# A change to a kernel

A Trainium2 kernel in Tile for eight cores. Each change is traced through the code before it is run; then its result is given, and at the end why.

## The inputs

From the reference program:

~~~python
D_MODEL = 2048
BATCH = 1
SEQ = 256
DEPTH = 2
CHUNK = 64
D_MIX = D_MODEL
SSD_HEAD_DIM = 64
SSD_INNER = D_MIX // 2
SSD_HEADS = SSD_INNER // SSD_HEAD_DIM
SSD_GROUPS = 2
SSD_STATE = 128
SSD_CONV = 4
ATT_HEAD_DIM = 64
ATT_HEADS = (D_MIX // 4) // ATT_HEAD_DIM
ATT_KV_HEADS = 2
WINDOW = 128
WIN_CHUNKS = WINDOW // CHUNK
POOL_DIM = D_MIX // 4
POOL_WINDOWS = (2, 4, 8, 16)
POOL_GROUPS = len(POOL_WINDOWS)
POOL_GROUP_DIM = POOL_DIM // POOL_GROUPS
D_FF = 5632
FFN_CONV = 3
EPS = 1e-6
Z_COLS = SSD_INNER
XBC_COLS = SSD_INNER + 2 * SSD_GROUPS * SSD_STATE
DT_COLS = SSD_HEADS
Q_COLS = ATT_HEADS * ATT_HEAD_DIM
KV_COLS = ATT_KV_HEADS * ATT_HEAD_DIM
IN_COLS = Z_COLS + XBC_COLS + DT_COLS + Q_COLS + 2 * KV_COLS + POOL_DIM
MIX_OUT = SSD_INNER + Q_COLS + POOL_DIM
kernel_name = "hybrid_ssd_swa_pool_sandwich"
_drawn_inputs = setup_float32
def setup_float32(seed: int = 0) -> dict:
    key = jax.random.key(0)
    ks = jax.random.split(key, 24)
    f32 = jnp.float32
    nrm = lambda k, shape, sc: jax.random.normal(k, shape, f32) * sc
    dt0 = jnp.exp(jax.random.uniform(ks[5], (DEPTH, SSD_HEADS), f32, np.log(1e-3), np.log(1e-1)))
    return {
        "x": jax.random.normal(ks[0], (BATCH, SEQ, D_MODEL), f32),
        "norm_mix_pre": 1.0 + nrm(ks[1], (DEPTH, D_MODEL), 0.05),
        "w_in": nrm(ks[2], (DEPTH, D_MODEL, IN_COLS), D_MODEL ** -0.5),
        "conv_w": nrm(ks[3], (DEPTH, SSD_CONV, XBC_COLS), SSD_CONV ** -0.5),
        "conv_b": nrm(ks[4], (DEPTH, XBC_COLS), 0.01),
        "dt_bias": dt0 + jnp.log(-jnp.expm1(-dt0)),
        "a_log": jnp.log(jax.random.uniform(ks[6], (DEPTH, SSD_HEADS), f32, 1.0, 16.0)),
        "d_skip": 1.0 + nrm(ks[7], (DEPTH, SSD_HEADS), 0.1),
        "ssd_norm": 1.0 + nrm(ks[8], (DEPTH, SSD_INNER), 0.05),
        "attn_sinks": nrm(ks[9], (DEPTH, ATT_HEADS), 1.0),
        "pool_w": nrm(ks[10], (DEPTH, POOL_GROUPS, POOL_GROUP_DIM, POOL_GROUP_DIM), POOL_GROUP_DIM ** -0.5),
        "pool_scale": 1.0 + nrm(ks[11], (DEPTH, POOL_DIM), 0.1),
        "w_out": nrm(ks[12], (DEPTH, MIX_OUT, D_MODEL), MIX_OUT ** -0.5),
        "norm_mix_post": 1.0 + nrm(ks[13], (DEPTH, D_MODEL), 0.05),
        "norm_ffn_pre": 1.0 + nrm(ks[14], (DEPTH, D_MODEL), 0.05),
        "ffn_up": nrm(ks[15], (DEPTH, D_MODEL, 2 * D_FF), D_MODEL ** -0.5),
        "ffn_conv_w": nrm(ks[16], (DEPTH, FFN_CONV, 2 * D_FF), FFN_CONV ** -0.5),
        "ffn_conv_b": nrm(ks[17], (DEPTH, 2 * D_FF), 0.01),
        "ffn_down": nrm(ks[18], (DEPTH, D_FF, D_MODEL), D_FF ** -0.5),
        "norm_ffn_post": 1.0 + nrm(ks[19], (DEPTH, D_MODEL), 0.05),
    }
def setup_float32(seed=0):
    import zlib
    import numpy as np
    out = dict(_drawn_inputs(seed))
    spreads = {}
    factors = {'conv_b': 4.257, 'attn_sinks': 4.812, 'ffn_conv_b': 4.865}
    for name, (base, spread) in spreads.items():
        noise = np.random.default_rng([zlib.crc32(name.encode()), seed]).standard_normal(out[name].shape)
        drawn = base * np.exp(spread * noise) if base else spread * noise
        out[name] = __import__('jax').numpy.asarray(drawn.astype(out[name].dtype))
    for name, factor in factors.items():
        out[name] = (out[name] * factor).astype(out[name].dtype)
    return out
def setup_inputs():
    return {k: jnp.asarray(v).astype(jnp.bfloat16) for k, v in setup_float32(0).items()}
~~~

## The kernel

This version passes the check below.

~~~python
import numpy as np
import ml_dtypes
import concourse.bass as bass
from concourse import mybir
BF = mybir.dt.bfloat16
F32 = mybir.dt.float32
I32 = mybir.dt.int32
ALU = mybir.AluOpType
ACTF = mybir.ActivationFunctionType
AX = mybir.AxisListType
NC8 = 8
KT = 16
HT = 128
OT = 16
NEG = -1.0e30
EPS = 1e-6
ALL8 = ("core_a", "core_b", "hbm")
def input_shard_spec():
    return {
        "ffn_down": (None, ALL8, None),
        "dt_bias": (None, ALL8),
        "a_log": (None, ALL8),
        "d_skip": (None, ALL8),
        "attn_sinks": (None, ALL8),
        "ssd_norm": (None, ALL8),
        "pool_scale": (None, ALL8),
        "pool_w": (None, ("core_a", "core_b"), None, "hbm"),
    }
def _tables():
    p = np.arange(128)
    ident = np.eye(128, dtype=np.float32)
    tri = (p[:, None] <= p[None, :]).astype(np.float32)
    negm = np.where(p[:, None] <= p[None, :], 0.0, NEG).astype(np.float32)
    cb = np.concatenate([ident, tri, negm], axis=1).astype(ml_dtypes.bfloat16)
    pf = np.zeros((8, 128, 384 + 128), np.float32)
    pb = np.zeros((8, 128, 384), np.float32)
    for c in range(8):
        slope = 2.0 ** (-8.0 * (c + 1) / 8.0)
        for T in range(2):
            q = 128 * T + p[:, None]
            k = np.arange(128 * (T + 1))[None, :]
            dist = np.abs(q - k)
            dc = q // 64 - k // 64
            ok = (dc == 0) | (dc == 1)
            b = np.where(ok, -slope * dist, NEG)
            if T == 0:
                pf[c, :, 0:128] = b
            else:
                pf[c, :, 128:384] = b
        r = np.arange(8)
        pf[c, 0:8, 384:512] = (r // 4 == c // 4)[:, None].astype(np.float32)
        win = (2, 4, 8, 16)[c // 2]
        s = np.arange(256)[:, None]
        t = np.arange(256)[None, :]
        cnt = np.minimum(t + 1, win)
        P = np.where((s <= t) & (s > t - win), 1.0 / cnt, 0.0) - (s == t)
        pb[c, :, 0:128] = P[0:128, 0:128]
        pb[c, :, 128:256] = P[0:128, 128:256]
        pb[c, :, 256:384] = P[128:256, 128:256]
    return cb, np.concatenate([pf.astype(ml_dtypes.bfloat16), pb.astype(ml_dtypes.bfloat16)], axis=2)
def kernel(tc, ins, outs):
    nc = tc.nc
    cb_np, pc_np = _tables()
    cb_d = nc.inline_tensor(cb_np, name="cbd")
    pc_d = nc.inline_tensor(pc_np, name="pcd")
    pid = nc.sync.partition_id()
    pidg = nc.gpsimd.partition_id()
    pida = nc.scalar.partition_id()
    ga = nc.s_assert_within(pida >> 2, 0, 1, skip_runtime_bounds_check_because="partition_id is below 8")
    gg = nc.s_assert_within(pidg >> 2, 0, 1, skip_runtime_bounds_check_because="partition_id is below 8")
    gs = nc.s_assert_within(pid >> 2, 0, 1, skip_runtime_bounds_check_because="partition_id is below 8")
    gh = nc.s_assert_within(pid >> 1, 0, 3, skip_runtime_bounds_check_because="partition_id is below 8")
    V, S, G = nc.vector, nc.scalar, nc.gpsimd
    class Ordered:
        def matmul(self, *a, **k):
            return tc.keep_in_program_order(nc.tensor.matmul(*a, **k))
        def transpose(self, *a, **k):
            return tc.keep_in_program_order(nc.tensor.transpose(*a, **k))
    T_ = Ordered()
    from contextlib import ExitStack
    es = ExitStack()
    with es:
        cpool = es.enter_context(tc.sbuf_pool(name="const", bufs=1))
        wpool = es.enter_context(tc.sbuf_pool(name="wts", bufs=1))
        xp = es.enter_context(tc.sbuf_pool(name="xchg", bufs=1))
        sp = es.enter_context(tc.sbuf_pool(name="work", bufs=2))
        st = es.enter_context(tc.sbuf_pool(name="stat", bufs=2))
        pmm = es.enter_context(tc.psum_pool(name="pmm", bufs=4))
        psm = es.enter_context(tc.psum_pool(name="psm", bufs=4))
        def mm_tile(dt=F32, shape=(128, 512)):
            return pmm.tile(list(shape), dt, name="mm", tag="mm")
        def sm_tile(dt=F32, shape=(128, 512)):
            return psm.tile(list(shape), dt, name="sm", tag="sm")
        rA = [xp.tile([128, 8, KT * OT], BF, name=f"rA{h}") for h in range(2)]
        rG = [xp.tile([128, 8, KT, OT], BF, name=f"rG{h}") for h in range(2)]
        rS = [xp.tile([8, HT], F32, name=f"rS{h}") for h in range(2)]
        hC = [xp.tile([128, KT, HT], BF, name=f"hC{h}") for h in range(2)]
        cc = es.enter_context(tc.collective(
            replica_groups=[list(range(8))],
            shared_outs=[t[:] for t in rA + rG + rS + hC], sems=20))
        S.preload_act_table_set("natural_log_exp_and_others")
        xt = [sp.tile([128, 2048], BF, name=f"xt{h}", tag="send") for h in range(2)]
        xo = sp.tile([2 * OT, 2048], BF, name="xo", tag="so")
        cb = cpool.tile([128, 384], BF, name="cb")
        trif = cpool.tile([128, 128], F32, name="trif")
        identf = cpool.tile([128, 128], F32, name="identf")
        onesf = cpool.tile([128, 128], F32, name="onesf")
        onesb = cpool.tile([128, 128], BF, name="onesb")
        pk = cpool.tile([128, 896], BF, name="pk")
        maskf = cpool.tile([8, 128], F32, name="maskf")
        pf, pb = pk[:, 0:512], pk[:, 512:896]
        rN = cpool.tile([128, 128], BF, name="rN")
        r2 = cpool.tile([64, 128], BF, name="r2")
        rF = sp.tile([8, 1408], BF, name="rF", tag="so")
        srow = cpool.tile([1, 16], BF, name="srow")
        identb, trib, negm = (cb[:, i * 128:(i + 1) * 128] for i in range(3))
        V.memset(onesb[:], 1.0)
        V.memset(onesf[:], 1.0)
        V.memset(r2[32:34, :], 0.0)
        epst = cpool.tile([128, 1], F32, name="epst")
        V.memset(epst[:], EPS)
        nc.sync.dma_start(xt[0][:], ins["x"][0, 0:HT, :])
        DA, DG = nc.scalar.dma_start, G.dma_start
        DA(cb[:], cb_d[:])
        norms = ("norm_mix_pre", "norm_mix_post", "norm_ffn_pre", "norm_ffn_post")
        cw = ins["conv_w"].rearrange("l t c -> (l t) c")
        offs_a = (pida * 128, ga * 128 + 1024, ga * 128 + 1280)
        offs_g = (pidg * 128, gg * 128 + 1024, gg * 128 + 1280)
        def nrow(D, i):
            D(rN[32 * i:32 * i + 32, :], ins[norms[i]].rearrange("l (k p) -> (l k) p", p=128))
        nrow(DA, 0)
        for j in range(3):
            DA(r2[8 * j:8 * j + 8, :], cw[:, bass.ds(offs_a[j], 128)])
        for j in range(3):
            DG(r2[24 + 2 * j:26 + 2 * j, :], ins["conv_b"][:, bass.ds(offs_g[j], 128)])
        for i in range(1, 4):
            nrow(DG, i)
        DG(r2[30:32, :], ins["ssd_norm"][:, :])
        DG(r2[32:34, 64:128], ins["pool_scale"][:, :])
        for i, (nm, n) in enumerate((("dt_bias", 4), ("a_log", 4), ("d_skip", 4), ("attn_sinks", 2))):
            DG(srow[0:1, 4 * i:4 * i + n], ins[nm].rearrange("l h -> (l h)").unsqueeze(0))
        DG(pk[:], pc_d[bass.ds(pidg, 1), :, :].rearrange("o p f -> (o p) f"))
        for h in range(2):
            DG(xo[OT * h:OT * h + OT, :], ins["x"][0, bass.ds(pidg * OT + h * HT, OT), :])
        FFC = ((0, 0, 704), (704, 5632 + 640, 64), (768, 5632, 640))
        fw = ins["ffn_conv_w"].rearrange("l t c -> (l t) c")
        for d0, s0, n in FFC:
            DG(rF[0:6, d0:d0 + n], fw[:, bass.ds(pidg * 704 + s0, n)])
            DG(rF[6:8, d0:d0 + n], ins["ffn_conv_b"][:, bass.ds(pidg * 704 + s0, n)])
        Wl = []
        bulk = []
        def wdma(dst, src, depth):
            i = nc.sync.dma_start(dst, src)
            if depth and len(bulk) >= depth:
                tc.add_manual_dep(i.ins, bulk[-depth], mybir.DependencyInfo(
                    mybir.DependencyClass.Sync, mybir.DependencyReason.DATA), reason="bulk load depth")
            bulk.append(i.ins.name)
        def load_in(l):
            W = {}
            Wl.append(W)
            win = ins["w_in"][l, :, :].rearrange("(k p) c -> p k c", p=128)
            dep = 3 if l else 0
            def col(name, off, n, dst=None, c0=0, parts=4):
                t = dst if dst is not None else wpool.tile([128, KT, n], BF, name=f"w_{name}", tag=f"w_{name}")
                st_ = KT // parts
                for i in range(parts):
                    wdma(t[:, i * st_:(i + 1) * st_, c0:c0 + n], win[:, i * st_:(i + 1) * st_, bass.ds(off, n)], dep)
                return t
            g = gs
            W["x"] = col("x", pid * 128 + 1024, 128)
            if l == 0:
                nc.sync.dma_start(xt[1][:], ins["x"][0, HT:2 * HT, :])
            vud = wpool.tile([128, KT, 194], BF, name="w_vud", tag="w_vud")
            W["B"] = col("B", g * 128 + 2048, 128)
            col("dt", pid * 2 + 2560, 2, dst=vud, c0=192, parts=1)
            W["C"] = col("C", g * 128 + 2304, 128)
            col("v", g * 64 + 3216, 64, dst=vud, c0=0, parts=2)
            col("u", gh * 128 + 3344, 128, dst=vud, c0=64)
            W["vud"] = vud
            W["z"] = col("z", pid * 128, 128)
            qk = wpool.tile([128, KT, 128], BF, name="w_qk", tag="w_qk")
            col("q", pid * 64 + 2576, 64, dst=qk, c0=0, parts=2)
            col("k", g * 64 + 3088, 64, dst=qk, c0=64, parts=2)
            W["qk"] = qk
            pw = wpool.tile([128, 64], BF, name="w_pw", tag="w_pw")
            wdma(pw[:], ins["pool_w"][l, 0, :, :], dep)
            W["pw"] = pw
        def load_o(l):
            W, dep = Wl[l], 3 if l else 4
            wo = [wpool.tile([128, 2048], BF, name=f"w_o{i}", tag=f"w_o{i}") for i in range(2)]
            for i in range(2):
                c = slice(1024 * i, 1024 * i + 1024)
                wdma(wo[1][0:64, c], ins["w_out"][l, bass.ds(pid * 64 + 1024, 64), c], dep)
                wdma(wo[1][64:128, c], ins["w_out"][l, bass.ds(pid * 64 + 1536, 64), c], dep)
            for i in range(2):
                c = slice(1024 * i, 1024 * i + 1024)
                wdma(wo[0][:, c], ins["w_out"][l, bass.ds(pid * 128, 128), c], dep)
            W["o"] = wo
        def load_up(l):
            W, dep = Wl[l], 3 if l else 4
            up = ins["ffn_up"][l, :, :].rearrange("(k p) c -> p k c", p=128)
            u0 = wpool.tile([128, KT, 512], BF, name="w_ua", tag="w_ua")
            u1 = wpool.tile([128, KT, 896], BF, name="w_ub", tag="w_ub")
            for k in range(0, KT, 4):
                for gv in range(2):
                    wdma(u0[:, k:k + 4, 256 * gv:256 * gv + 256], up[:, k:k + 4, bass.ds(pid * 704 + 5632 * gv, 256)], dep)
            for k in range(0, KT, 2):
                wdma(u1[:, k:k + 2, 0:448], up[:, k:k + 2, bass.ds(pid * 704 + 256, 448)], dep)
                if k % 8 == 0:
                    wdma(u1[:, k:k + 8, 448:512], up[:, k:k + 8, bass.ds(pid * 704 + (5632 + 640), 64)], dep)
                wdma(u1[:, k:k + 2, 512:896], up[:, k:k + 2, bass.ds(pid * 704 + (5632 + 256), 384)], dep)
            W["up"] = {}
            for j in range(2):
                W["up"][j], W["up"][6 + j] = (u0, 128 * j), (u0, 256 + 128 * j)
            for j in range(2, 6):
                W["up"][j] = (u1, 128 * (j - 2))
            for j in range(8, 11):
                W["up"][j] = (u1, 512 + 128 * (j - 8))
        def load_dn(l):
            W, dep = Wl[l], 3 if l else 4
            dns = []
            for k in range(6):
                n = 128 if k < 5 else 64
                t = wpool.tile([128, 2048], BF, name=f"w_dn{k}", tag=f"w_dn{k}") if k < 5 else dn5
                for i in range(2):
                    c = slice(1024 * i, 1024 * i + 1024)
                    wdma(t[0:n, c], ins["ffn_down"][l, 128 * k:128 * k + n, c], dep)
                dns.append(t)
            W["dn"] = dns
        dn5 = cpool.tile([128, 2048], BF, name="dn5")
        V.memset(dn5[64:128, :], 0.0)
        act5 = [cpool.tile([128, HT], BF, name=f"act5_{h}") for h in range(2)]
        for h in range(2):
            V.memset(act5[h][64:128, :], 0.0)
        load_in(0)
        load_o(0)
        load_up(0)
        load_dn(0)
        pcN = cpool.tile([128, 128], F32, name="pcN")
        pc2 = cpool.tile([128, 34], F32, name="pc2")
        pcF = cpool.tile([128, 11, 8], F32, name="pcF")
        scf = cpool.tile([128, 16], F32, name="scf")
        nega = cpool.tile([128, 4], F32, name="nega")
        dg = [cpool.tile([128, 12, 128], BF, name=f"diag{l}") for l in range(2)]
        def gcol(nm, l):
            return pcN[:, nm * 32 + l * 16:nm * 32 + l * 16 + 16]
        def make_diag(l):
            for j in range(3):
                for t in range(4):
                    c = 8 * j + 4 * l + t
                    V.tensor_scalar(dg[l][:, 4 * j + t, :], identb, pc2[:, c:c + 1], None, op0=ALU.mult)
        ps = sm_tile(BF, (128, 32))
        T_.transpose(ps[:], rN[0:32, :], identb[0:32, 0:32])
        V.tensor_copy(pcN[:, 0:32], ps[:])
        def params_mix():
            V.tensor_copy(trif[:], trib)
            ps = sm_tile(BF, (128, 34))
            T_.transpose(ps[:], r2[0:34, :], identb[0:34, 0:34])
            V.tensor_copy(pc2[:], ps[:])
            make_diag(0)
            ps = sm_tile(F32, (128, 16))
            T_.matmul(ps[:, 0:14], onesb[0:1, :], srow[0:1, 0:14], start=True, stop=True)
            for hd in range(2):
                T_.matmul(ps[64 * hd:64 * hd + 64, 14:16], onesb[0:1, 0:64],
                          srow[0:1, 8 + hd:12:2], start=True, stop=True)
            V.tensor_copy(scf[:], ps[:])
            S.activation(nega[:], scf[:, 4:8], ACTF.Exp)
        def params_rest():
            tc.keep_in_program_order(V.tensor_copy(maskf[:], pf[0:8, 384:512]))
            ps = sm_tile(BF, (128, 128))
            T_.transpose(ps[:], rN[:], identb)
            V.tensor_copy(pcN[:, 32:128], ps[:, 32:128])
            ps = sm_tile(BF, (128, 11, 8))
            for j in range(11):
                T_.transpose(ps[:, j, :], rF[:, 128 * j:128 * j + 128], identb[0:8, 0:8])
            V.tensor_copy(pcF[:], ps[:])
            make_diag(1)
            ps = sm_tile(BF, (128, KT, 2 * OT))
            for k in range(KT):
                T_.transpose(ps[:, k, :], xo[:, k * 128:(k + 1) * 128], identb[0:2 * OT, 0:2 * OT])
            for h in range(2):
                V.tensor_copy(xres[h][:], ps[:, :, OT * h:OT * h + OT])
        xres = [cpool.tile([128, KT, OT], F32, name=f"xres{h}") for h in range(2)]
        raw = [cpool.tile([128, 3 + 256], BF, name=f"raw{j}") for j in range(3)]
        for j in range(3):
            V.memset(raw[j][:, 0:3], 0.0)
        xbc = [cpool.tile([128, 3, HT], BF, name=f"xbc{h}") for h in range(2)]
        kT = cpool.tile([64, 256], BF, name="kT")
        vu = [cpool.tile([128, 192], BF, name=f"vu{h}") for h in range(2)]
        xdt = [cpool.tile([128, 2, 64], BF, name=f"xdt{h}") for h in range(2)]
        la = [cpool.tile([128, 2], F32, name=f"la{h}") for h in range(2)]
        laB = [cpool.tile([128, 2, 128], F32, name=f"laB{h}") for h in range(2)]
        ncum = [cpool.tile([128, 2], F32, name=f"ncum{h}") for h in range(2)]
        halo = cpool.tile([128, 11, 2], F32, name="halo")
        def rsqrt(ss, shape, scale, name):
            y = st.tile(list(shape), F32, name=f"y_{name}", tag=f"y_{name}")
            S.activation(y[:], ss, ACTF.Ln, scale=scale, bias=epst[0:shape[0], :])
            S.activation(y[:], y[:], ACTF.Exp, scale=-0.5)
            return y
        def bk(ap):
            return ap.unsqueeze(2).to_broadcast([128, KT, OT])
        def bt(ap):
            return ap.unsqueeze(1).to_broadcast([128, KT, OT])
        def col_sum(sq):
            ps = sm_tile(F32, (128, OT))
            for k in range(KT):
                T_.matmul(ps[:], onesb[:], sq[:, k, :], start=(k == 0), stop=(k == KT - 1))
            return ps
        nsem = [0]
        def next_sem():
            s = cc.sems[nsem[0]]
            nsem[0] += 1
            return s
        def a2a(h, src):
            s = next_sem()
            inc = cc.remote_dma_broadcast_einops(rA[h][:], src[:], remote_sem=s, rearrange="R p S f -> S p R f")
            cc.wait_inc(s, inc, acquire=[rA[h][:]])
        def ag(h, src):
            s = next_sem()
            inc = cc.remote_dma_broadcast_einops(rG[h][:], src[:], remote_sem=s, repeat="R p k t -> S p R k t")
            cc.wait_inc(s, inc, acquire=[rG[h][:]])
        def sigmoid(x, shape):
            sg = sp.tile(list(shape), F32, name="sg", tag=f"sg{shape[1]}")
            x_ = x if len(x.shape) == 3 else x.unsqueeze(1)
            S.activation(sg[:], x_, ACTF.Exp, scale=-1.0)
            S.activation(sg[:], sg[:], ACTF.Ln, bias=1.0)
            S.activation(sg[:], sg[:], ACTF.Exp, scale=-1.0)
            return sg
        def mixer(l, h):
            W = Wl[l]
            c0, c1 = HT * h, HT * (h + 1)
            nk = HT * (h + 1)
            sink = scf[:, 12 + l:13 + l]
            def proj(w):
                ps = mm_tile(F32, (128, HT))
                for k in range(KT):
                    if l:
                        T_.matmul(ps[:].rearrange("p (r t) -> p r t", r=8), w[:, k, :], rG[h][:, :, k, :],
                                  start=(k == 0), stop=(k == KT - 1))
                    else:
                        T_.matmul(ps[:], w[:, k, :], hC[h][:, k, :], start=(k == 0), stop=(k == KT - 1))
                return ps
            def ev(o, i_):
                if l == 0:
                    V.tensor_tensor(o, i_, rrow[h][:], op=ALU.mult)
                else:
                    S.activation(o, i_, ACTF.Copy)
            for j, nm in enumerate(("x", "B", "C")):
                ps = proj(W[nm])
                if l and j == 0:
                    for i in range(2):
                        V.tensor_copy(hC[h][:, 8 * i:8 * i + 8, :].rearrange("p k (r t) -> p k r t", r=8),
                                      rG[h][:, :, 8 * i:8 * i + 8, :].rearrange("p r k t -> p k r t"))
                if l == 0 and j == 0:
                    pre2(h)
                ev(raw[j][:, 3 + c0:3 + c1], ps[:])
                if l == 0 and h == 0 and j == 0:
                    params_mix()
                if l == 0 and h == 1 and j == 2:
                    params_rest()
                yield 1.05, 0.0, True, (11.0, 16.0, 20.5)[j] if l == 0 else 0.0
            psv = mm_tile(F32, (128, 194))
            for k in range(KT):
                T_.matmul(psv[:], hC[h][:, k, :], W["vud"][:, k, :], start=(k == 0), stop=(k == KT - 1))
            xb = st.tile([128, 2], F32, name="xb", tag="xb")
            if l == 0:
                V.scalar_tensor_tensor(xb[:], psv[:, 192:194], rcol[h][:], scf[:, 0:2], op0=ALU.mult, op1=ALU.add)
            else:
                V.tensor_tensor(xb[:], psv[:, 192:194], scf[:, 2 * l:2 * l + 2], op=ALU.add)
            ab = st.tile([128, 2], F32, name="ab", tag="ab")
            V.scalar_tensor_tensor(ab[:], xb[:], -1.0, xb[:], op0=ALU.mult, op1=ALU.min)
            e = st.tile([128, 2], F32, name="e", tag="e")
            S.activation(e[:], ab[:], ACTF.Exp)
            S.activation(e[:], e[:], ACTF.Ln, bias=1.0)
            dtv = st.tile([128, 2], F32, name="dtv", tag="dtv")
            V.scalar_tensor_tensor(dtv[:], xb[:], 0.0, e[:], op0=ALU.max, op1=ALU.add)
            V.scalar_tensor_tensor(la[h][:], dtv[:], -1.0, nega[:, 2 * l:2 * l + 2], op0=ALU.mult, op1=ALU.mult)
            V.tensor_copy(laB[h][:], la[h][:].unsqueeze(2).to_broadcast([128, 2, 128]))
            S.activation(vu[h][:], psv[:, 0:192], ACTF.Copy, scale=rcol[h][:] if l == 0 else 1.0)
            yield 1.6, 0.0, False
            xb3 = sp.tile([128, 3, HT], F32, name="xb3", tag="xb3")
            for j in range(3):
                ps = sm_tile(F32, (128, HT))
                for t in range(4):
                    T_.matmul(ps[:], dg[l][:, 4 * j + t, :], raw[j][:, c0 + t:c0 + t + HT], start=(t == 0), stop=(t == 3))
                V.tensor_scalar(xb3[:, j, :], ps[:], pc2[:, 24 + 2 * j + l:25 + 2 * j + l], -40.0, op0=ALU.add, op1=ALU.max)
            sg = sigmoid(xb3[:], (128, 3, HT))
            V.tensor_tensor(xbc[h][:], xb3[:], sg[:], op=ALU.mult)
            xsT, Ct = xbc[h][:, 0, :], xbc[h][:, 2, :]
            yield 0.8, 0.0, True, 23.5 if l == 0 else 0.0
            pz = proj(W["z"])
            zc = sp.tile([128, HT], F32, name="zc", tag="zc")
            if l == 0:
                V.tensor_tensor(zc[:], pz[:], rrow[h][:], op=ALU.mult)
                V.tensor_scalar(zc[:], zc[:], -40.0, None, op0=ALU.max)
            else:
                V.tensor_scalar(zc[:], pz[:], -40.0, None, op0=ALU.max)
            yield 1.05, 0.0, False
            while h and ("ssd", l) not in done:
                yield 0.0, 0.3, False
            pcum = sm_tile(F32, (128, 2))
            if h:
                T_.matmul(pcum[:], onesf[:], la[0][:], start=True, stop=False)
            T_.matmul(pcum[:], trif[:], la[h][:], start=(h == 0), stop=True)
            V.tensor_scalar(ncum[h][:], pcum[:], -1.0, None, op0=ALU.mult)
            prow = sm_tile(F32, (128, 2, 128))
            for hd in range(2):
                if h:
                    T_.matmul(prow[:, hd, :], laB[0][:, hd, :], onesf[:], start=True, stop=False)
                T_.matmul(prow[:, hd, :], laB[h][:, hd, :], trif[:], start=(h == 0), stop=True)
            arg = sp.tile([128, 2, HT], F32, name="arg", tag="arg")
            V.tensor_tensor(arg[:], prow[:], negm.unsqueeze(1).to_broadcast([128, 2, 128]), op=ALU.add)
            decs = []
            for sblk in range(h + 1):
                dec = sp.tile([128, 2, HT], F32, name="dec", tag=f"dec{sblk}")
                src = arg if sblk == h else prow
                for hd in range(2):
                    S.activation(dec[:, hd, :], src[:, hd, :], ACTF.Exp, bias=ncum[sblk][:, hd:hd + 1])
                decs.append(dec)
            pp = sm_tile(F32, (128, HT))
            if h:
                T_.matmul(pp[:], vu[0][:, 64:192], pb[:, 128:256], start=True, stop=False)
                T_.matmul(pp[:], vu[1][:, 64:192], pb[:, 256:384], start=False, stop=True)
            else:
                T_.matmul(pp[:], vu[0][:, 64:192], pb[:, 0:128], start=True, stop=True)
            ppb = sp.tile([128, HT], BF, name="ppb", tag="ppb")
            S.activation(ppb[:], pp[:], ACTF.Copy)
            yield 0.9, 0.0, True, 26.8 if l == 0 else 0.0
            pqk = proj(W["qk"])
            if l == 0 and h == 1:
                load_in(1)
            qT = sp.tile([64, HT], BF, name="qT", tag="qT")
            if l == 0:
                V.tensor_tensor(qT[:], pqk[0:64, :], rrow[h][0:64, :], op=ALU.mult)
                V.tensor_tensor(kT[:, c0:c1], pqk[64:128, :], rrow[h][64:128, :], op=ALU.mult)
            else:
                V.tensor_copy(qT[:], pqk[0:64, :])
                S.activation(kT[:, c0:c1], pqk[64:128, :], ACTF.Copy)
            yield 1.05, 0.0, False
            px = sm_tile(BF, (128, 128))
            T_.transpose(px[:], xsT, identb)
            V.tensor_tensor(xdt[h][:], px[:].rearrange("p (h c) -> p h c", h=2),
                            dtv[:].unsqueeze(2).to_broadcast([128, 2, 64]), op=ALU.mult)
            M = []
            for sblk in range(h + 1):
                pcb = sm_tile(F32, (128, HT))
                T_.matmul(pcb[:], xbc[sblk][:, 1, :], Ct, start=True, stop=True)
                m = sp.tile([128, 2, HT], BF, name=f"M{sblk}", tag=f"M{sblk}")
                V.tensor_tensor(m[:], decs[sblk][:], pcb[:].unsqueeze(1).to_broadcast([128, 2, HT]), op=ALU.mult)
                M.append(m)
            sg = sigmoid(zc[:], (128, 1, HT))
            sz = sp.tile([128, HT], F32, name="sz", tag="sz")
            V.tensor_tensor(sz[:], zc[:], sg[:, 0, :], op=ALU.mult)
            if not h:
                done.add(("ssd", l))
            cat = sp.tile([128, HT], BF, name="cat", tag="cat")
            pS = sm_tile(F32, (128, 256))
            T_.matmul(pS[:, 0:nk], qT[:], kT[:, 0:nk], start=True, stop=True)
            s = sp.tile([128, 256], F32, name="s", tag="s")
            bias = pf[:, 0:128] if h == 0 else pf[:, 128:384]
            V.scalar_tensor_tensor(s[:, 0:nk], pS[:, 0:nk], 0.125, bias, op0=ALU.mult, op1=ALU.add)
            yield 0.4, 0.5, False
            py = sm_tile(F32, (128, HT))
            for hd in range(2):
                for sblk in range(h + 1):
                    T_.matmul(py[64 * hd:64 * hd + 64, :], xdt[sblk][:, hd, :], M[sblk][:, hd, :],
                              start=(sblk == 0), stop=(sblk == h))
            yv = sp.tile([128, HT], F32, name="yv", tag="yv")
            V.scalar_tensor_tensor(yv[:], xsT, scf[:, 14 + l:15 + l], py[:], op0=ALU.mult, op1=ALU.add)
            yg = sp.tile([128, HT], F32, name="yg", tag="yg")
            V.tensor_tensor(yg[:], sz[:], yv[:], op=ALU.mult)
            sq = sp.tile([128, HT], BF, name="sqy", tag="sqy")
            S.activation(sq[:], yg[:], ACTF.Square)
            nm = st.tile([128, 1], F32, name="nm", tag="nm")
            V.tensor_reduce(nm[:], s[:, 0:nk], axis=AX.X, op=ALU.max)
            V.tensor_scalar(nm[:], nm[:], sink, -1.0, op0=ALU.max, op1=ALU.mult)
            den = st.tile([128, 1], F32, name="den", tag="den")
            p = s
            S.activation(p[:, 0:nk], s[:, 0:nk], ACTF.Exp, bias=nm[:], accum_out=den[:])
            es_ = st.tile([128, 1], F32, name="es", tag="es")
            S.activation(es_[:], sink, ACTF.Exp, bias=nm[:])
            pm = sm_tile(F32, (128, HT))
            T_.matmul(pm[64:128, :], W["pw"][:], ppb[:], start=True, stop=True)
            V.tensor_scalar(cat[64:128, :], pm[64:128, :], pc2[64:128, 32 + l:33 + l], None, op0=ALU.mult)
            yield 0.4, 0.8, False
            pss = sm_tile(F32, (1, HT))
            T_.matmul(pss[:], onesb[:, 0:1], sq[:], start=True, stop=True)
            ssr = sp.tile([1, HT], F32, name="ssr", tag="ssr")
            V.tensor_copy(ssr[:], pss[:])
            sem = next_sem()
            inc = cc.remote_dma_broadcast_einops(rS[h][:], ssr[:], remote_sem=sem, repeat="R p f -> S (R p) f")
            cc.wait_inc(sem, inc, acquire=[rS[h][:]])
            V.tensor_tensor(den[:], den[:], es_[:], op=ALU.add)
            V.reciprocal(den[:], den[:])
            pbf = sp.tile([128, 256], BF, name="pbf", tag="pbf")
            V.tensor_scalar(pbf[:, 0:nk], p[:, 0:nk], den[:], None, op0=ALU.mult)
            yield 0.1, 0.6, False
            ppt = sm_tile(BF, (128, 2, HT))
            for b in range(h + 1):
                T_.transpose(ppt[:, b, :], pbf[:, 128 * b:128 * b + 128], identb)
            pT = sp.tile([128, 2, HT], BF, name="pT", tag="pT")
            V.tensor_copy(pT[:, 0:h + 1, :], ppt[:, 0:h + 1, :])
            yield 0.2, 0.4, False
            po = sm_tile(F32, (64, HT))
            for b in range(h + 1):
                T_.matmul(po[:], vu[b][:, 0:64], pT[:, b, :], start=(b == 0), stop=(b == h))
            S.activation(cat[0:64, :], po[:], ACTF.Copy)
            yield 0.1, 0.8, False
            pt = sm_tile(F32, (128, HT))
            T_.matmul(pt[:], maskf[:], rS[h][:], start=True, stop=True)
            r = rsqrt(pt[:], (128, HT), 1.0 / 512, "s")
            yn = sp.tile([128, HT], BF, name="yn", tag="yn")
            V.scalar_tensor_tensor(yn[:], yg[:], pc2[:, 30 + l:31 + l], r[:], op0=ALU.mult, op1=ALU.mult)
            yield 0.2, 1.0, False
            send = sp.tile([128, 8, KT, OT], BF, name="send", tag="send")
            for k4 in range(4):
                ps = mm_tile(F32, (128, 512))
                for i in range(4):
                    k = 4 * k4 + i
                    T_.matmul(ps[:, i * 128:(i + 1) * 128], W["o"][1][:, k * 128:(k + 1) * 128], cat[:], start=True, stop=False)
                    T_.matmul(ps[:, i * 128:(i + 1) * 128], W["o"][0][:, k * 128:(k + 1) * 128], yn[:], start=False, stop=True)
                evac(send, k4, ps)
            a2a(h, send[:].rearrange("p s k t -> p s (k t)"))
            if l == 0 and h == 1:
                load_o(1)
            yield 2.1, 4.2, False
        def evac(send, k4, ps):
            o = send[:, :, 4 * k4:4 * k4 + 4, :].rearrange("p s k t -> p k s t")
            i_ = ps[:].rearrange("p (k s t) -> p k s t", k=4, s=8)
            if k4 == 3:
                V.tensor_copy(o[:, 0:2], i_[:, 0:2])
                S.activation(o[:, 2:4], i_[:, 2:4], ACTF.Copy)
            elif k4 % 2:
                V.tensor_copy(o, i_)
            else:
                S.activation(o, i_, ACTF.Copy)
        def norm_step(l, h, which, last=False):
            gpost = gcol(1 if which == 0 else 3, l)
            pm = sm_tile(F32, (128, KT, OT))
            for r in range(8):
                T_.matmul(pm[:].rearrange("p k t -> p (k t)"), identb, rA[h][:, r, :], start=(r == 0), stop=(r == 7))
            sq = st.tile([128, KT, OT], BF, name="sq", tag="sq")
            S.activation(sq[:], pm[:], ACTF.Square)
            mg = sp.tile([128, KT, OT], F32, name="mg", tag="mg")
            V.tensor_tensor(mg[:], pm[:], bk(gpost), op=ALU.mult)
            yield 1.3, 0.6, False
            ps = col_sum(sq)
            r1 = rsqrt(ps[:], (128, OT), 1.0 / 2048, "c")
            V.tensor_tensor(mg[:], mg[:], bt(r1[:]), op=ALU.mult)
            if last:
                xf = sp.tile([128, KT * OT], BF, name="hs", tag="hs")
                for q in range(2):
                    V.tensor_tensor(xf[:, 128 * q:128 * q + 128].rearrange("p (t k) -> p t k", t=OT),
                                    xres[h][:, q::2, :].rearrange("p k t -> p t k"),
                                    mg[:, q::2, :].rearrange("p k t -> p t k"), op=ALU.add)
                xfin[h] = xf
                yield 0.5, 1.6, False
                return
            V.tensor_tensor(xres[h][:], xres[h][:], mg[:], op=ALU.add)
            gpre = gcol(2, l) if which == 0 else gcol(0, l + 1)
            sq = st.tile([128, KT, OT], BF, name="sq", tag="sq")
            S.activation(sq[:], xres[h][:], ACTF.Square)
            xg = sp.tile([128, KT, OT], F32, name="mg", tag="mg")
            V.tensor_tensor(xg[:], xres[h][:], bk(gpre), op=ALU.mult)
            yield 0.5, 2.0, False
            ps = col_sum(sq)
            r2 = rsqrt(ps[:], (128, OT), 1.0 / 2048, "c")
            hs = sp.tile([128, KT, OT], BF, name="hs", tag="hs")
            V.tensor_tensor(hs[:], xg[:], bt(r2[:]), op=ALU.mult)
            ag(h, hs)
            yield 0.5, 3.8, True
        def ffn(l, h):
            W = Wl[l]
            hT = rG[h]
            def w(t, j):
                return pcF[:, j, 3 * l + t:3 * l + t + 1]
            while h and ("up", l) not in done:
                yield 0.0, 0.3, True
            if h:
                corr = st.tile([128, 11, 2], F32, name="corr", tag="corr")
                ctmp = st.tile([128, 11], F32, name="ctmp", tag="ctmp")
                w0 = pcF[:, :, 3 * l]
                w1 = pcF[:, :, 3 * l + 1]
                V.tensor_tensor(corr[:, :, 0], halo[:, :, 1], w1, op=ALU.mult)
                V.tensor_tensor(ctmp[:], halo[:, :, 0], w0, op=ALU.mult)
                V.tensor_tensor(corr[:, :, 0], corr[:, :, 0], ctmp[:], op=ALU.add)
                V.tensor_tensor(corr[:, :, 1], halo[:, :, 1], w0, op=ALU.mult)
            act = [sp.tile([128, HT], BF, name=f"act{i}", tag=f"act{i}") for i in range(5)] + [act5[h]]
            def tile_conv(j, c):
                wt, o = W["up"][j]
                ps = mm_tile(F32, (128, HT))
                for k in range(KT):
                    T_.matmul(ps[:].rearrange("p (r t) -> p r t", r=8), wt[:, k, o:o + 128],
                              hT[:, :, k, :], start=(k == 0), stop=(k == KT - 1))
                S.activation(c, ps[:], ACTF.Identity, scale=w(2, j), bias=pcF[:, j, 6 + l:7 + l])
                V.scalar_tensor_tensor(c[:, 1:HT], ps[:, 0:HT - 1], w(1, j), c[:, 1:HT], op0=ALU.mult, op1=ALU.add)
                V.scalar_tensor_tensor(c[:, 2:HT], ps[:, 0:HT - 2], w(0, j), c[:, 2:HT], op0=ALU.mult, op1=ALU.add)
                if h:
                    V.tensor_tensor(c[:, 0:2], c[:, 0:2], corr[:, j, :], op=ALU.add)
                else:
                    V.tensor_copy(halo[:, j, :], ps[:, HT - 2:HT])
            for b in range(3):
                cg = sp.tile([128, 2, HT], F32, name="cg", tag="cg")
                cv = sp.tile([128, 2, HT], F32, name="cv", tag="cv")
                for i in range(2):
                    tile_conv(2 * b + i, cg[:, i, :])
                    yield 1.05, 0.0, True
                V.tensor_scalar(cg[:], cg[:], -7.0, None, op0=ALU.max) if b < 2 else [
                    V.tensor_scalar(cg[:, 0, :], cg[:, 0, :], -7.0, None, op0=ALU.max),
                    V.tensor_copy(cv[0:64, 1, :], cg[64:128, 1, :]),
                    V.tensor_scalar(cg[0:64, 1, :], cg[0:64, 1, :], -7.0, None, op0=ALU.max)]
                u = sp.tile([128, 2, HT], F32, name="u", tag="u")
                if b < 2:
                    views = [(cg[:], u[:])]
                else:
                    views = [(cg[:, 0, :], u[:, 0, :]), (cg[0:64, 1, :], u[0:64, 1, :])]
                for x_, u_ in views:
                    S.activation(u_, x_, ACTF.Square)
                    V.tensor_scalar(u_, u_, 0.0713548162726, 1.59576912161, op0=ALU.mult, op1=ALU.add)
                    V.tensor_tensor(u_, u_, x_, op=ALU.mult)
                    S.activation(u_, u_, ACTF.Exp, scale=-1.0)
                    S.activation(u_, u_, ACTF.Ln, bias=1.0)
                    S.activation(u_, u_, ACTF.Exp, scale=-1.0)
                for i in range(2):
                    j = 2 * b + i
                    n = 128
                    if j < 5:
                        tile_conv(6 + j, cv[:, i, :])
                        yield 1.05, 0.0, True
                    else:
                        n = 64
                    V.tensor_tensor(cv[0:n, i, :], cv[0:n, i, :], cg[0:n, i, :], op=ALU.mult)
                    V.tensor_tensor(act[j][0:n, :], cv[0:n, i, :], u[0:n, i, :], op=ALU.mult)
            if l == 0 and h == 1:
                load_up(1)
            if not h:
                done.add(("up", l))
            send = sp.tile([128, 8, KT, OT], BF, name="send", tag="send")
            pss = [mm_tile(F32, (128, 512)) for _ in range(4)]
            for fs in ((0, 1, 2, 3), (4, 5)):
                for k4 in range(4):
                    for i in range(4):
                        k = 4 * k4 + i
                        for f in fs:
                            T_.matmul(pss[k4][:, i * 128:(i + 1) * 128], W["dn"][f][:, k * 128:(k + 1) * 128], act[f][:],
                                      start=(f == 0 and i == 0), stop=(f == 5 and i == 3))
                    if fs[0] == 4:
                        evac(send, k4, pss[k4])
                if fs[0] == 0:
                    yield 4.2, 0.0, False
            a2a(h, send[:].rearrange("p s k t -> p s (k t)"))
            if l == 0 and h == 1:
                load_dn(1)
            yield 2.1, 4.2, False
        def final(h):
            ps = sm_tile(BF, (128, 2, 128))
            for q in range(2):
                T_.transpose(ps[:, q, :], xfin[h][:, 128 * q:128 * q + 128], identb)
            so = sp.tile([128, 256], BF, name="hs", tag="hs")
            V.tensor_copy(so[:], ps[:].rearrange("p q c -> p (q c)"))
            rO = hC[h][:].rearrange("p (r k) t -> p r (k t)", r=8)
            sem = next_sem()
            inc = cc.remote_dma_broadcast_einops(rO, so[:], remote_sem=sem, repeat="R p f -> S p R f")
            cc.wait_inc(sem, inc, acquire=[rO])
            nc.sync.dma_start(outs[0][0, HT * h:HT * (h + 1), :].rearrange("(r t) (k c) -> (t k) r c", r=8, c=256), rO)
        rcol = [cpool.tile([128, 1], F32, name=f"rcol{h}") for h in range(2)]
        rrow = [sp.tile([128, HT], F32, name=f"rrow{h}", tag="cg") for h in range(2)]
        def pre(h):
            yield 0.0, 0.0, False, (0.0, 10.2)[h]
            for k4 in range(4):
                ps = sm_tile(BF, (128, 512))
                for i in range(4):
                    k = 4 * k4 + i
                    T_.transpose(ps[:, i * 128:(i + 1) * 128], xt[h][:, k * 128:(k + 1) * 128], identb)
                for i in range(4):
                    k = 4 * k4 + i
                    o = hC[h][:, k, :]
                    i_ = ps[:, i * 128:(i + 1) * 128]
                    if i % 2:
                        V.tensor_scalar(o, i_, pcN[:, k:k + 1], None, op0=ALU.mult)
                    else:
                        S.activation(o, i_, ACTF.Copy, scale=pcN[:, k:k + 1])
            if not h:
                V.tensor_copy(identf[:], identb)
            ssx = st.tile([128, 1], F32, name="ssx", tag="ssx")
            tc.keep_in_program_order(S.activation(xt[h][:], xt[h][:], ACTF.Square, accum_out=ssx[:]))
            y = rsqrt(ssx[:], (128, 1), 1.0 / 2048, "x")
            V.tensor_copy(rcol[h][:], y[:])
            rBs[h] = sp.tile([128, 128], F32, name="rB", tag="rB")
            V.tensor_copy(rBs[h][:], y[:].to_broadcast([128, 128]))
            yield 1.7, 0.6, True
        def pre2(h):
            ps = sm_tile(F32, (128, HT))
            rB = rBs[h]
            T_.matmul(ps[:], rB[:], identf[:], start=True, stop=True)
            V.tensor_copy(rrow[h][:], ps[:])
        done = set()
        rBs = [None, None]
        xfin = [None, None]
        def half(h):
            yield from pre(h)
            for l in range(2):
                yield from mixer(l, h)
                yield from norm_step(l, h, 0)
                yield from ffn(l, h)
                yield from norm_step(l, h, 1, last=(l == 1))
            final(h)
        gens = [half(0), half(1)]
        ready, bulky, pe = [4.5, 10.2], [False, False], 0.0
        while any(g is not None for g in gens):
            live = [i for i in range(2) if gens[i] is not None]
            i = min(live, key=lambda i: (max(ready[i], pe), bulky[i], i))
            t0 = max(ready[i], pe)
            try:
                cost, lat, nb, *at = next(gens[i])
            except StopIteration:
                gens[i] = None
                continue
            pe = t0 + cost
            ready[i] = max([pe + lat] + at)
            bulky[i] = nb
~~~

## The check

Each version is built for the chip and then run in the instruction-level simulator with its race detector on. The run must end, and the outputs must be finite and agree with the reference within bounds. A version can fail by a data race, a semaphore race, a deadlock, NaN or inf, wrong values, a read of memory that it has not written, or a refusal by the build. The simulator fills memory that was never written with NaN and refuses most reads of bytes that still belong to an earlier tile. Tile gives a tile its slot at its first write; tiles of one tag take their slots in the order in which the code first writes them, while other ready work may be reordered; a deadlock over slots is found when the kernel is built.

## Change 1, to the kernel above

~~~diff
--- before.py
+++ after.py
@@ -258,6 +258,7 @@
             T_.transpose(ps[:], r2[0:34, :], identb[0:34, 0:34])
             V.tensor_copy(pc2[:], ps[:])
             make_diag(0)
+        def params_scal():
             ps = sm_tile(F32, (128, 16))
             T_.matmul(ps[:, 0:14], onesb[0:1, :], srow[0:1, 0:14], start=True, stop=True)
             for hd in range(2):
@@ -352,10 +353,14 @@
                         V.tensor_copy(hC[h][:, 8 * i:8 * i + 8, :].rearrange("p k (r t) -> p k r t", r=8),
                                       rG[h][:, :, 8 * i:8 * i + 8, :].rearrange("p r k t -> p k r t"))
                 if l == 0 and j == 0:
-                    pre2(h)
-                ev(raw[j][:, 3 + c0:3 + c1], ps[:])
-                if l == 0 and h == 0 and j == 0:
-                    params_mix()
+                    ps0 = ps
+                else:
+                    if l == 0 and j == 1:
+                        pre2(h)
+                        ev(raw[0][:, 3 + c0:3 + c1], ps0[:])
+                    ev(raw[j][:, 3 + c0:3 + c1], ps[:])
+                if l == 0 and h == 0 and j:
+                    (params_mix, params_scal)[j - 1]()
                 if l == 0 and h == 1 and j == 2:
                     params_rest()
                 yield 1.05, 0.0, True, (11.0, 16.0, 20.5)[j] if l == 0 else 0.0
@@ -663,10 +668,14 @@
             inc = cc.remote_dma_broadcast_einops(rO, so[:], remote_sem=sem, repeat="R p f -> S p R f")
             cc.wait_inc(sem, inc, acquire=[rO])
             nc.sync.dma_start(outs[0][0, HT * h:HT * (h + 1), :].rearrange("(r t) (k c) -> (t k) r c", r=8, c=256), rO)
+        junk = sp.tile([128, 2048], BF, name="junk", tag="so")
         rcol = [cpool.tile([128, 1], F32, name=f"rcol{h}") for h in range(2)]
         rrow = [sp.tile([128, HT], F32, name=f"rrow{h}", tag="cg") for h in range(2)]
         def pre(h):
-            yield 0.0, 0.0, False, (0.0, 10.2)[h]
+            yield 0.0, 0.0, False, (0.0, 9.8)[h]
+            ssx = st.tile([128, 1], F32, name="ssx", tag="ssx")
+            if h:
+                S.activation(junk[:], xt[h][:], ACTF.Square, accum_out=ssx[:])
             for k4 in range(4):
                 ps = sm_tile(BF, (128, 512))
                 for i in range(4):
@@ -682,8 +691,8 @@
                         S.activation(o, i_, ACTF.Copy, scale=pcN[:, k:k + 1])
             if not h:
                 V.tensor_copy(identf[:], identb)
-            ssx = st.tile([128, 1], F32, name="ssx", tag="ssx")
-            tc.keep_in_program_order(S.activation(xt[h][:], xt[h][:], ACTF.Square, accum_out=ssx[:]))
+            if not h:
+                tc.keep_in_program_order(S.activation(xt[h][:], xt[h][:], ACTF.Square, accum_out=ssx[:]))
             y = rsqrt(ssx[:], (128, 1), 1.0 / 2048, "x")
             V.tensor_copy(rcol[h][:], y[:])
             rBs[h] = sp.tile([128, 128], F32, name="rB", tag="rB")
~~~

### Trace

1. The diff, hunk by hunk.
 - Hunk 1 cuts `params_mix` in two. The `ps`/`scf`/`nega` part becomes `params_scal` (one "sm" PSUM tile).
 - Hunk 2, in `mixer`, holds the layer 0 j=0 result as `ps0` (an "mm" PSUM tile). It moves `pre2(h)` and the evacuation of `raw[0]` to j=1, and calls `params_mix` at j=1 and `params_scal` at j=2 for h=0.
 - Hunk 3 adds `junk`, [128, 2048] BF, in pool `sp` with tag "so". It changes the start time from 10.2 to 9.8. It creates `ssx` earlier, and for h=1 issues the Square into `junk` before the transposes.
 - Hunk 4 keeps the old in-place Square only for h=0.

2. Hunk 1: is `scf` or `nega` read before it is written? `params_scal()` runs at h=0, j=2. The first readers are `V.scalar_tensor_tensor(xb[:], psv[:, 192:194], rcol[h][:], scf[:, 0:2], ...)` and then `nega[:, 2 * l:...]`, both in the section after the j loop. `sink = scf[:, 12 + l:13 + l]` is only a view, and its first instruction comes later. In the schedule, could half 1 reach `psv` before half 0 has run j=2? Half 1 has at-times of 11.0, 16.0 and 20.5 in its j loop too. With equal ready times `min` falls to `bulky` and then to index, so half 0 takes each step first. `params_scal` reads `onesb` and `srow`, and nothing that stayed behind in `params_mix`. The split closes at those lines.

3. Hunk 1, continued: `pc2`, `dg[0]` and `trif`. `params_mix` now runs at h=0, j=1. The first `dg[l]` reader is the conv section after `psv`, and `trif` is read by `pcum`, later still. `psv` itself uses neither. All are written first.

4. Hunk 2: is `raw[0]` always evacuated?
 - l=0, j=0: `ps0 = ps`, no evacuation.
 - l=0, j=1: `pre2(h)`, then `ev(raw[0][:, 3 + c0:3 + c1], ps0[:])`, then `ev(raw[1]...)`.
 - l=0, j=2: `ev(raw[2]...)`.
 - l=1, any j: the outer `if` is false and the inner one needs l == 0, so `ev(raw[j]...)` runs alone.
 `ps0` is a local of each generator, so the two halves do not mix.

5. PSUM slots for "mm", bufs=4. Between j=0 and j=1, each half may hold one `ps0` and one B tile: at most four live. Half 0's j=0 tile is released by `ev(raw[0])` in its own j=1 step, which needs `rrow[0]`, which needs `rB` of half 0. The allocation order is x0, possibly x1, then B0, B1, so the fifth tile waits only on x0. The evacuation of x0 needs the `pre2(0)` matmul, issued on the PE before that fifth tile's matmuls. No cycle arises from these slots.

6. `rrow[h]` has tag "cg" in `sp`, two tiles for two slots. `pre2(0)` and `pre2(1)` still write them in that order, before any `cg` of `ffn`. `rB` has two slots and two tiles. These hold.

7. Hunk 3: `junk` is 2048 BF elements, 4096 bytes per partition. Tag "so" already holds `xo`, [32, 2048] BF, also 4096 bytes. The slot size does not grow, so space is unaffected. The operand is legal: ScalarE reads SBUF, writes SBUF, and takes an accumulator output.

8. Which slot does `junk` receive? `sp = ...(name="work", bufs=2)`, so tag "so" has two slots. The first writes in code order are:
 - `xo`, by `DG(xo[OT * h:...])`: slot 0.
 - `rF`, by `DG(rF[0:6, ...])`: slot 1.
 - `junk`, by `S.activation(junk[:], xt[h][:], ACTF.Square, accum_out=ssx[:])` in `pre(1)`: a third tile, which must wait until `xo` or `rF` is released.
 The `sp.tile` call is not the moment of allocation; the Square is.

9. Who releases `xo` and `rF`? The only reads of `rF` are `T_.transpose(ps[:, j, :], rF[:, 128 * j:...], ...)`, and of `xo` `T_.transpose(ps[:, k, :], xo[:, k * 128:...], ...)`. Both are in `params_rest`, which is called under `if l == 0 and h == 1 and j == 2`. So the Square of half 1 waits for PE transposes of half 1's third projection step.

10. Can those transposes run without the Square? Data first: they read DMA'd tiles and `identb`, with no direct dependence on `ssx`. PE order next: every `T_` instruction is wrapped in `tc.keep_in_program_order`. Among those traced earlier is `pre2(1)`, called at h=1, j=1: `T_.matmul(ps[:], rB[:], identf[:], start=True, stop=True)`. It must stand ahead of the `params_rest` transposes on the PE.

11. What does that matmul need? `rB` is written by `V.tensor_copy(rBs[h][:], y[:].to_broadcast([128, 128]))`, `y` comes from `rsqrt(ssx[:], ...)`, and for h=1 `ssx` is written only by the Square into `junk`, because the in-place form is now under `if not h`. The ring is:
 - Square(1) waits for a "so" slot, from the transposes of `rF` or `xo`.
 - Those transposes wait behind the `pre2(1)` matmul on the PE.
 - That matmul waits for `rB`, `y`, `ssx`, thus for Square(1).

12. Is there an escape? Reordering the ScalarE or VectorE work does not help, since each remaining edge is a data dependence, a slot release, or the fixed PE order. The other half cannot free the slots: `params_rest` is called only by half 1. The earlier in-place form wrote `xt[h]`, already held in "send", and needed no new slot, so no such ring existed there. Even without `pre2`, `ev(raw[j])` for half 1 reads `rrow[1]`, which hangs on the same chain.

13. Hunks 3 and 4, the rest. For h=0 `ssx` is still written by the in-place Square, after the transposes, as before. For h=1 the Square reads `xt[1]`, written by its DMA, and leaves it intact for the transposes. `ssx` has two slots for two tiles. The values would be right if the Square could run. Moving 10.2 to 9.8 alters only when the generator resumes; whatever that order, half 1's own sequence from `pre` to j=1 to j=2 is fixed.

14. Weighing. The splits in hunks 1 and 2 close. The third tile in the two-slot tag "so" closes a cycle on every schedule, made of the slot wait, the PE program order and the `ssx` chain. It is met while the kernel is built, before any value or race could count. The forecast is a deadlock over slots.

Verdict before the run: it deadlocks (chance of passing: 3 in 100).

### Result

The version deadlocked.

~~~text
concourse.bass_interp.DeadlockException: Deadlock detected!
Tile junk_306 (needed by I-374, InstActivation from kernel.py::678) is waiting for a slot of tag 'so' of pool 'work' (bufs=2); all of that tag's slots are held by rF_145, xo_135.
Tile w_vud_856 (needed by I-862, InstDMACopy from kernel.py::153) is waiting for a slot of tag 'w_vud' (without tag= or offset=, a tile's tag is its name) of pool 'wts' (bufs=1); all of that tag's slots are held by w_vud_191.
If the tiles on a line above must be live at the same time, raise bufs= for their tag or give some of them another tag.
Core 0, ins I-412, InstActivation from kernel.py::298 deadlocked waiting for instruction I-374, InstActivation from kernel.py::678 to complete in instruction I-412
Core 0, ins I-413, InstActivation from kernel.py::299 deadlocked waiting for instruction I-412, InstActivation from kernel.py::298 to complete in instruction I-413
Core 0, ins I-414, InstTensorCopy from kernel.py::697 deadlocked waiting for instruction I-413, InstActivation from kernel.py::299 to complete in instruction I-414
Core 0, ins I-416, InstTensorCopy from kernel.py::699 deadlocked waiting for instruction I-413, InstActivation from kernel.py::299 to complete in instruction I-416
Core 0, ins I-490, InstMatmult from kernel.py::76 deadlocked waiting for instruction I-416, InstTensorCopy from kernel.py::699 to complete in instruction I-490
Core 0, ins I-491, InstTensorCopy from kernel.py::705 deadlocked waiting for instruction I-490, InstMatmult from kernel.py::76 to complete in instruction I-491
Core 0, ins I-492, InstTensorTensor from kernel.py::346 deadlocked waiting for instruction I-491, InstTensorCopy from kernel.py::705 to complete in instruction I-492
Core 0, ins I-493, InstTensorTensor from kernel.py::346 deadlocked waiting for instruction I-491, InstTensorCopy from kernel.py::705 to complete in instruction I-493
[cut]
~~~

## Trying a fix

Steps 8 to 11 found this fault. `junk_306` is the third tile of tag 'so', refused by `rF_145` and `xo_135`; I-374 is the Square of half 1, while I-412 through I-416 and the matmul I-490 are its dependants, ahead of the transposes that would free a slot.

~~~diff
--- before.py
+++ after.py
@@ -669,5 +669,5 @@
             cc.wait_inc(sem, inc, acquire=[rO])
             nc.sync.dma_start(outs[0][0, HT * h:HT * (h + 1), :].rearrange("(r t) (k c) -> (t k) r c", r=8, c=256), rO)
-        junk = sp.tile([128, 2048], BF, name="junk", tag="so")
+        junk = xt[0]
         rcol = [cpool.tile([128, 1], F32, name=f"rcol{h}") for h in range(2)]
         rrow = [sp.tile([128, HT], F32, name=f"rrow{h}", tag="cg") for h in range(2)]
~~~

The Square of half 1 now writes `xt[0]`, which already owns a slot and has no reader left after the transposes and in-place Square of half 0. Those are traced before `pre(1)` resumes and need nothing from half 1, so the ring is open. No SBUF is added. The slot of `xt[0]` stays held slightly longer, but the first later `send` write comes far behind. A fault hidden behind the deadlock is the remaining risk, a small one. Chance of passing: 93 in 100.

The patched version passed the check.

The run confirms that the version with `junk = xt[0]` builds and ends without a deadlock, race or wrong value; it was not run on a chip. The patch cures the fault for the check. It adds an order: the Square of half 1 now follows the transposes and the in-place Square of half 0, which also read `xt[0]`. A tile of its own in `cpool` would avoid that wait for 4096 bytes per partition, if they fit.

## Why change 1 failed

The deciding rule comes from the message and from the account of Tile in the check: a tile takes its slot at its first write and waits until a holder is released.

Before the change the Square of half 1 wrote `xt[h]` in place, a tile that already held its slot, so no release by `params_rest` stood in front of `ssx`.

On a chip. The build stops while the instructions are being ordered, so no program exists and nothing reaches a chip.

The trace in hindsight. The forecast of a deadlock was right, and steps 8 to 11 decided it.

Step 13 is false where it says "Moving 10.2 to 9.8 alters only when the generator resumes". `ready` starts at 10.2 for half 1, so max(10.2, 9.8) is still 10.2 and nothing moves.

The last sentence of step 12 is false too: `rrow[1]` is written only by `pre2(1)`, so it cannot hang on the chain "without `pre2`". The evacuations that read it release "mm" tiles, and the C tile of half 1 can take a slot that half 0 released. The ring needs the `pre2(1)` matmul.

Step 5 gives "x0, possibly x1, then B0, B1". Run by hand, half 0 takes j=1 at 11.9 and half 1 takes j=0 at 12.95, so the order is x0, B0, x1, B1; its conclusion stands.

The pass of the patched version, which keeps the split of `params_mix` and the held `ps0`, agrees with steps 2 to 5 that these hunks close.

To carry over. When a scratch tile is added to an existing tag, count the tiles holding that tag's slots at its first write. Then check whether the instructions that release them stand, by data, by kept engine order or by another wait for a slot, behind the new write's own result.
